# A change to a kernel

A Trainium2 kernel in raw Bass. Each change is traced through the code before it is run; then its result is given, and at the end why.

## The inputs

From the reference program:

~~~python
D_MODEL = 1024
BATCH = 1
SEQ = 256
DEPTH = 2
POOL_WINDOWS = (2, 4, 8, 16)
POOL_GROUP = 128
POOL_WIDTH = POOL_GROUP * len(POOL_WINDOWS)
ATTN_HEADS = 8
HEAD_DIM = 64
ATTN_WIDTH = ATTN_HEADS * HEAD_DIM
MOBA_BLOCK = 256
MOBA_TOPK = 3
Q_CHUNK = 64
RNN_BLOCKS = 10
RNN_BLOCK = 128
RNN_WIDTH = RNN_BLOCKS * RNN_BLOCK
RNN_CONV = 4
RG_C = 8.0
D_FF = 2816
FFN_CONV = 3
EPS = 1e-6
NEG_INF = -1e30
N_EVEN = (DEPTH + 1) // 2
N_ODD = DEPTH // 2
DEPTH_2 = 1
N_BRANCH = 4
D_MIX = D_MODEL // N_BRANCH
HEAD_A = 64
H_A = D_MIX // HEAD_A
LORA_W = 32
LORA_A = 32
LORA_V = 32
LORA_G = 64
LNX_EPS = 64e-5
CHUNK = 128
GROUP_B = 64
G_B = D_MIX // GROUP_B
CONV_K = 3
GROUP_D = 16
G_D = D_MIX // GROUP_D
N_STATE = 64
D_FF_2 = 4 * D_MODEL
LN_EPS = 1e-5
A_COLS = 3 * D_MIX + LORA_W + LORA_A + LORA_G
B_COLS = 2 * D_MIX
C_COLS = 3 * D_MIX
D_COLS = D_MIX
GATE_COLS = N_BRANCH * D_MODEL
OFF_B = A_COLS
OFF_C = OFF_B + B_COLS
OFF_D = OFF_C + C_COLS
OFF_G = OFF_D + D_COLS
def setup_inputs(seed=0):
    out = dict(first_inputs(seed))
    for name, value in second_inputs(seed + 1).items():
        if name != "x":
            out[name + "_2"] = value
    return out
def setup_inputs(seed=0):
    import zlib
    import numpy as np
    out = dict(_drawn_inputs(seed))
    spreads = {}
    factors = {'pa_q_gain': 5.107,
     'pa_k_gain': 5.546,
     'rg_conv_b': 2.992,
     'rg_b_a': 64.0,
     'rg_b_x': 47.717,
     'ffn_conv_b': 5.204,
     'rwkv_w2_2': 8.0,
     'rwkv_a0_2': 8.0,
     'rwkv_a2_2': 4.32,
     'rwkv_kk_2': 26.56,
     'rwkv_ka_2': 6.289,
     'rwkv_rk_2': 3.112,
     'rwkv_lnx_w_2': 8.0,
     'rwkv_lnx_b_2': 64.0,
     'sg_ln_w_2': 8.0,
     'sg_ln_b_2': 64.0,
     'sg_bs_2': 7.443,
     's5_a_re_2': 64.0,
     's5_a_im_2': 64.0,
     's5_b_re_2': 64.0,
     's5_b_im_2': 64.0,
     's5_c_re_2': 64.0,
     's5_c_im_2': 64.0,
     's5_log_dt_2': 64.0}
    for name, (base, spread) in spreads.items():
        noise = np.random.default_rng([zlib.crc32(name.encode()), seed]).standard_normal(out[name].shape)
        drawn = base * np.exp(spread * noise) if base else spread * noise
        out[name] = __import__('jax').numpy.asarray(drawn.astype(out[name].dtype))
    for name, factor in factors.items():
        out[name] = (out[name] * factor).astype(out[name].dtype)
    return out
~~~

## The kernel

This version passes the check below. Parts that the changes do not touch are left out, as marked.

~~~python
from contextlib import ExitStack
import concourse.bass as bass
import numpy as np
from concourse import mybir
F32 = mybir.dt.float32
F32R = mybir.dt.float32r
ALU = mybir.AluOpType
ACT = mybir.ActivationFunctionType
AX = mybir.AxisListType.X
MUL, ADD, SUB, MAX, MIN = ALU.mult, ALU.add, ALU.subtract, ALU.max, ALU.min
T = 256
TWO_PI = 6.283185307179586
# ... lines 13 to 21 left out
VOFF, NVEC = {}, 0
# ... lines 23 to 35 left out
def const_arrays():
# ... lines 37 to 44 left out
    hi = np.where(k <= q + 128, k - (q + 128), -1e34)
    c["dm"] = np.concatenate([lo, hi], 1)
    n = np.arange(1, 257)
    c["invc"] = np.tile(np.concatenate([1.0 / np.minimum(n, w) for w in (2, 4, 8, 16)]), (128, 1))
# ... lines 49 to 61 left out
    st = np.zeros((128, 4, 8))
# ... lines 63 to 65 left out
    return [np.concatenate([np.asarray(c[n], np.float32) for n, _ in names], 1) for names in (CONSTS, CONSTS2)]
def split8(nk):
# ... lines 68 to 86 stand in the diff
        for m in ms:
            k = 0
            for n in split8(nk):
                o.append((w, m, k, n))
                k += n
    ada = iter(range(24))
# ... lines 93 to 103 stand in the diff
        if m == 1:
# ... lines 105 to 119 left out
    for at in PLAN:
# ... lines 121 to 139 left out
NR, NS, AHEAD = 6, 5, 3
# ... lines 141 to 144 left out
        self.sem, self.n, self.at = sem, 0, {}
    def up(self, key, by=1):
        self.n += by
        self.at[key] = self.n
        return self.sem, by
    def alias(self, key):
        self.at[key] = self.n
    def wait_ge(self, e, key=None):
        if not Signal.dry:
            v, k = self.n if key is None else self.at[key], (id(e), id(self))
            if Signal.passed.get(k, 0) < v:
                Signal.passed[k] = v
                e.wait_ge(self.sem, v)
class Blank:
    def then_inc(self, *_):
        return self
# ... lines 161 to 164 left out
def build(nc, d, out):
    with ExitStack() as ctx:
        cnt = [0]
        def alloc(stack, name, shape, dt=F32):
            cnt[0] += 1
            return stack.enter_context(nc.sbuf_tensor(f"{name}_{cnt[0]}", shape, dt))
        def signal(name):
            return Signal(ctx.enter_context(nc.semaphore("s_" + name)))
        ps = [ctx.enter_context(nc.psum_tensor(f"ps{i}", [128, 512], F32)) for i in range(8)]
        cst = alloc(ctx, "cst", [128, NCONST])
        vec = alloc(ctx, "vec", [128, NVEC])
        x = alloc(ctx, "x", [128, 8, T])
        hh = alloc(ctx, "hh", [128, 8, T + 2], F32R)
        hl = alloc(ctx, "hl", [128, 8, T + 2], F32R)
# ... lines 179 to 183 left out
        rst = alloc(ctx, "rst", [128, T])
        sqa = alloc(ctx, "sqa", [128, T])
        sqt = alloc(ctx, "sqt", [128, 3, T])
        shw = alloc(ctx, "shw", [128, 3])
        dmy = alloc(ctx, "dmy", [128, 1])
        cosT = alloc(ctx, "cosT", [128, 8, T])
        sinT = alloc(ctx, "sinT", [128, 8, T])
# ... lines 191 to 194 left out
        sc32 = alloc(ctx, "sc32", [128, 8, 32])
        mrow = alloc(ctx, "mrow", [128, 512])
        st = ExitStack()
# ... lines 198 to 207 stand in the diff
        tb = alloc(st, "tb", [128, 16 + T])
# ... lines 209 to 217 stand in the diff
        hidl = [alloc(st, "hidl", [128, 22, T], F32R)] * 2
# ... lines 219 to 224 left out
        st = ExitStack()
# ... lines 226 to 235 left out
        st = ExitStack()
# ... lines 237 to 244 left out
        st = ExitStack()
# ... lines 246 to 254 left out
        N, NR_, MK = (alloc(s2, n, [128, 2, 4, 128]) for n in ("N", "NR", "MK"))
# ... lines 256 to 274 left out
        st = ExitStack()
# ... lines 276 to 287 left out
        X, Y, Q, NL = v4(bks), v4(ve), v4(kr), v4(al_)
        S0 = [ve[:, i, :].rearrange("p (j i) -> p j i", j=2) for i in range(4)]
# ... lines 290 to 295 stand in the diff
            n = dict(CONSTS)[name]
            return cst[:, COFF[name] + lo:COFF[name] + (n if hi is None else hi)]
        def P(name, i=0, n=1):
            return vec[:, VOFF[name] + i:VOFF[name] + i + n]
        def bc(name):
            return C(name).unsqueeze(1).to_broadcast([128, 4, 128])
        ones, blk, ident = C("ones"), C("blk"), C("ident")
        cpar = [s5p[:, n, :] for n in range(20)]
# ... lines 304 to 317 left out
        def tail(w, m, nk=8):
            return chunks(w, m, nk)[-1][0]
        gslot, turns, before, held = {}, 0, {}, [None] * 3
        for m, n in (at for at in PLAN if isinstance(at, tuple)):
            if n:
# ... lines 323 to 325 left out
                before[m, n] = held[i], held[j]
# ... lines 327 to 334 stand in the diff
        square, sum_v, sum_g, stat = signal("square"), signal("sum_dve"), signal("sum_pool"), signal("stat")
        mean, root, scaled, hhigh, hlow = (signal(n) for n in ("mean", "root", "scaled", "hhigh", "hlow"))
# ... lines 337 to 343 stand in the diff
        sv_act, sv_dve = signal("sconv_act"), signal("sconv_dve")
        sg_pe, sg_act, sg_dve = signal("sg_pe"), signal("sg_act"), signal("sg_dve")
        s5_pe, s5_act, s5_dve, s5_pool = signal("s5_pe"), signal("s5_act"), signal("s5_dve"), signal("s5_pool")
        rw_pe, rw_act, rw_dve = signal("rwkv_pe"), signal("rwkv_act"), signal("rwkv_dve")
        fin = signal("final")
        where = {}
# ... lines 350 to 353 left out
        def width(n):
# ... lines 355 to 360 stand in the diff
            freed = {}
            held = set()
            spin = [0]
            def mm(o, l, r, start=True, stop=True):
                return e.matmul(o, l, r, start=start, stop=stop)
            def take(key):
# ... lines 367 to 376 left out
            def give(key, s, ev):
                b = where[key]
                held.discard(b)
                freed[b] = s, ev
# ... lines 381 to 395 left out
            def project(w, ms, n):
                linear(w, ms, lambda k: (hh[:, k, 0:T], hl[:, k, 0:T]), 8, lambda k: hlow.wait_ge(e, (n, "scaled", k)))
# ... lines 398 to 415 left out
            def stats(n):
                p = take(("stat", n))
                (sum_g if n else sum_v).wait_ge(e, (n, 6))
                mm(p[:, 0:T], ones, sqa[:, :], True, False)
                square.wait_ge(e, (n, 7))
                mm(p[:, 0:T], ones, sqt[:, 2, :], False).then_inc(*stat.up(n))
                give(("stat", n), mean, n)
            def residual(n, w, nk, of, need, also=None):
                for ms in ([0, 1], [2], [3], [4], [5], [6], [7]) if nk == 8 else [[m] for m in range(8)]:
                    linear(w, ms, of, nk, need)
                    for m in ms:
                        give((w, m), resid, (n, m))
                        if also:
                            also(m)
# ... lines 430 to 448 left out
            def mod_turn():
                r, ada["late"] = ada["late"], None
                if r is not None:
                    p = take(("mod", r))
                    ada_act.wait_ge(e, r)
                    for q in range(4):
                        t = e.transpose(p[:, q * 128:q * 128 + 128], mrow[:, q * 128:q * 128 + 128], ident)
# ... lines 456 to 477 stand in the diff
                        at_act.wait_ge(e, ("v", 3))
                        for j in range(4):
# ... lines 480 to 540 stand in the diff
                early(n)
                for i, at in enumerate(EARLY[n]):
                    give(at, ff_dve, (l, "lift", i))
# ... lines 544 to 554 left out
                def also(m):
# ... lines 556 to 866 left out
        def scalar_program(e):
            split = [0]
            ada = [0]
            def act(o, i, func, scale=1.0, bias=0.0, acc=None):
                return e.activation(o, i, func, bias=bias, scale=scale, accum_out=acc)
# ... lines 872 to 881 left out
            def out_of(w, m, nk=8):
                through.wait_ge(e, tail(w, m, nk))
                return ps[where[w, m]][:, 0:T]
            def gather(n, m):
# ... lines 886 to 892 left out
                elif n:
                    stat.wait_ge(e, n - 1)
                act(sqt[:, 2 if m == 7 else m % 2, :], x[:, m, :], ACT.Square).then_inc(*square.up((n, m)))
                if m == 5 and n:
                    act(dmy[:, :], C("ones", 0, 1), ACT.Sqrt)
            def stats(n):
# ... lines 899 to 905 stand in the diff
                        ada_dve.wait_ge(e, "gsc")
                        sh = mod[:, 24 * (n - 4):24 * (n - 4) + 8].unsqueeze(2).to_broadcast([128, 8, 2])
                        act(hh[:, :, T:T + 2], sh, ACT.Copy).then_inc(*hhigh.up((n, "shift")))
                act(hh[:, m, 0:T], x[:, m, :], ACT.Copy, gain(n, m)).then_inc(*hhigh.up((n, m)))
            def h_tiles(n):
# ... lines 911 to 947 left out
            def s5_params():
# ... lines 949 to 963 left out
                for n in range(8):
# ... lines 965 to 967 left out
                    act(sinT[:, n, :], a, ACT.Sin, 6.283185).then_inc(*par_act.up(("sin", n)))
                    act(cosT[:, n, :], z, ACT.Sin, 6.283185).then_inc(*par_act.up(("cos", n)))
                    yield
            steps = s5_params()
            def pool_attn():
# ... lines 973 to 1044 stand in the diff
                        mod_step()
                residual(1, "pa_w_out", 8, also)
# ... lines 1047 to 1290 left out
            def relu_ffn():
# ... lines 1292 to 1296 left out
                for m in range(32):
# ... lines 1298 to 1302 left out
                    else:
                        if m > 3:
                            ff_dve.wait_ge(e, (2, "lo", m - 4))
                        act(r, out_of("ffn_w1", m), ACT.Relu).then_inc(*ff_act.up((2, "relu", m)))
                    ff_act.wait_ge(e, (2, "relu", m))
                    act(r, r, ACT.Square).then_inc(*ff_act.up((2, "sq", m)))
                    if m:
# ... lines 1310 to 1328 stand in the diff
            conv_ffn(1)
# ... lines 1330 to 1334 left out
        def vector_program(e):
            split = [0]
            ada = {"n": 0, "late": None}
            def tt(o, a, b, op):
                return e.tensor_tensor(o, a, b, op)
            def ts(o, a, s1, s2, op0, op1=None):
                return e.tensor_scalar(o, a, s1, None, op0) if s2 is None else e.tensor_scalar(o, a, s1, s2, op0, op1)
            def stt(o, a, s, b, op0, op1):
                return e.scalar_tensor_tensor(out=o, in0=a, scalar=s, in1=b, op0=op0, op1=op1)
            def low_of(lo, src, hi):
                return tt(lo, src, hi.bitcast(F32), SUB)
            def feed(c):
                while split[0] < min(c + AHEAD + 1, len(order)):
                    n = split[0]
                    split[0] += 1
                    if n in turn:
                        nk, j = order[n][3], turn[n] % NS
                        high.wait_ge(e, n)
                        low_of(wlo[j][:, 0:nk, :], ring[n % NR][:, 0:nk, :], whi[j][:, 0:nk, :]).then_inc(*low.up(n))
            def out_of(w, m, nk=8):
                through.wait_ge(e, tail(w, m, nk))
                return ps[where[w, m]][:, 0:T]
            def stats(n):
                stat.wait_ge(e, n)
                ts(rst[:, :], ps[where["stat", n]][:, 0:T], 1.0 / 1024, 1e-6, MUL, ADD).then_inc(*mean.up(n))
                root.wait_ge(e, n)
                e.reciprocal(rst[:, :], rst[:, :]).then_inc(*mean.up(("rst", n)))
# ... lines 1362 to 1386 left out
            def lift(o, n, i):
                w, m = EARLY[n][i]
                p = out_of(w, m)
                if n > 3:
                    e.tensor_copy(shw[:, i:i + 1], ps[where[w, m]][:, T:T + 1]).then_inc(*shifted.up((n, i)))
                return tt(o, p, rst[:, :], MUL)
# ... lines 1393 to 1414 left out
            def mod_step():
                n = ada["n"]
                ada["n"] += 1
                feed(number["ada_w", n, 1])
                if n % 8 == 7:
                    ada["late"] = n // 8
# ... lines 1421 to 1433 left out
            def s5_params():
# ... lines 1435 to 1495 left out
                for n in range(8):
# ... lines 1497 to 1508 left out
                    ts(z, a, 0.25, None, ADD).then_inc(*par_dve.up(("z", n)))
                    round_off(z, tmp).then_inc(*par_dve.up(("cos", n)))
                    yield
# ... lines 1512 to 1592 stand in the diff
                    if m == 0:
                        mod_step()
# ... lines 1595 to 2012 left out
            def relu_ffn():
# ... lines 2014 to 2017 left out
                def low_of_hid(m):
                    ff_act.wait_ge(e, (2, "hi", m))
                    low_of(hid2l[:, m, :], zz[:, m % 4, :], hid2h[:, m, :]).then_inc(*ff_dve.up((2, "lo", m)))
                for m in range(32):
                    feed(tail("ffn_w1", m))
                    if m:
# ... lines 2024 to 2042 stand in the diff
            conv_ffn(1)
            for _ in steps:
# ... lines 2045 to 2049 left out
            for k in range(8):
                stt(x[:, k, :], x[:, k, :], P("final_g", k), rst[:, :], MUL, MUL).then_inc(*fin.up(k))
        def gpsimd_program(e):
            def add_squares(n):
                for m in range(1, 7):
# ... lines 2055 to 2060 stand in the diff
                rg_act.wait_ge(e, ("i", m))
                e.tensor_tensor(ii[:, m, :], ii[:, m, :], xr[:, m, :], MUL).then_inc(*rg_pool.up(("ix", m)))
            add_squares(3)
            add_squares(4)
# ... lines 2065 to 2073 stand in the diff
                    if n - NR in turn:
                        low.wait_ge(e, n - NR)
                    else:
                        through.wait_ge(e, n - NR)
                if w == "rg_w_out":
                    src, dst = d[w][k], ring[i][:, :, :].rearrange("p a b -> p (a b)")
                elif w == "ada_w":
                    r, c = (m % 8) * 128, (m // 8) * 2048 + k * 1024
                    src, dst = d[w][r:r + 128, c:c + 1024], ring[i][:, :, :].rearrange("p a b -> p (a b)")
                else:
                    src, dst = d[w][m, :, k:k + nk, :], ring[i][:, 0:nk, :]
                e.dma_start(dst, src).then_inc(*landed[i].up(n, 16))
            for m in range(8):
                fin.wait_ge(e, m)
                e.dma_start(out[:, m, :], x[:, m, :]).then_inc(*x_out.up("all", 16))
# ... lines 2089 to 2095 stand in the diff
            program(Blank())
        Signal.dry, Signal.passed = False, {}
# ... lines 2098 to 2139 left out
    o["pa_w_in"] = tiles(a["pa_w_in"][0])
    o["pool_w"] = a["pa_pool_w"][0].transpose(1, 0, 2)
    o["pa_w_out"] = tiles(a["pa_w_out"][0])
    o["rg_w_in"] = tiles(a["rg_w_in"][0])
# ... lines 2144 to 2149 left out
    o["w_in"] = tiles(a["w_in_2"][0])
# ... lines 2151 to 2175 left out
~~~

## The check

Each version is built for the chip and then run in the instruction-level simulator with its race detector on. The run must end, and the outputs must be finite and agree with the reference within bounds. A version can fail by a data race, a semaphore race, a deadlock, NaN or inf, wrong values, a read of memory that it has not written, or a refusal by the build. The simulator fills memory that was never written with NaN and refuses most reads of bytes that still belong to an earlier tile.

## Change 1, to the kernel above

~~~diff
--- before.py
+++ after.py
@@ -68,19 +68,23 @@
     n = -(-nk // 8)
     return [nk // n + (i < nk % n) for i in range(n)]
 ADA_IN = ((), (2, 5, 8, 11, 14, 17, 19, 21))
-ADA_PA = (3, 4, 5, 6, 7, 8, 9)
 ADA_RG = ((5, 7, 9), (1, 3, 5, 7, 8))
 YW = ((0, 2), (2, 2), (4, 2), (6, 4))
 EARLY = [
-    [("pa_w_in", 4), ("pa_w_in", 5), ("pa_w_in", 6)],
+    [("pa_w_in", 4)],
     [("ffn_w_in0", 0), ("ffn_w_in0", 22), ("ffn_w_in0", 1)],
     [("rg_w_in", 10), ("rg_w_in", 11), ("rg_w_in", 12)],
     [("ffn_w_in1", 0), ("ffn_w_in1", 22), ("ffn_w_in1", 1)],
     [("w_in", 6), ("w_in", 2), ("w_in", 3)],
     [("ffn_w1", 0), ("ffn_w1", 1), ("ffn_w1", 2)],
 ]
-HEAD_NORMS = {8: (), 9: (), 10: (0, 1), 11: (2, 3), 12: (4,), 13: (5,), 14: (6,), 15: (7,)}
 RI = ((), (), (), (), (), (), (0, 1), (2, 3), (4, 5), (6,), (7,), (8,), (9,)) + ((),) * 7
+ATTN = [
+    4, 8, 5, 9, 6, ("N", 0), 10, ("B", 0), 7, ("S", 0), 11, ("S", 1), ("P", 0), 12, ("N", 1), ("S", 2), ("P", 1), ("T", 0),
+    13, ("B", 1), ("S", 3), ("P", 2), ("T", 1), ("A",), 14, ("S", 4), ("P", 3), ("T", 2), 15, ("S", 5), ("P", 4), ("T", 3), ("A",),
+    3, ("V",), ("S", 6), ("P", 5), ("T", 4), 2, ("O", 0), ("S", 7), ("P", 6), ("T", 5), ("A",), 1, ("O", 1), ("P", 7), ("T", 6),
+    ("A",), 0, ("T", 7), ("O", 2), ("G", 3), ("A",), ("G", 2), ("A",), ("O", 3), ("G", 1), ("A",), ("G", 0),
+]
 def weight_order():
     o = []
     def whole(w, nk, ms):
@@ -93,11 +97,10 @@
     def columns():
         n = next(ada)
         o.extend(("ada_w", n, z, 0) for z in range(2))
-    whole("pa_w_in", 8, range(4, 16))
-    for i in range(11):
-        if 1 <= i < 5:
-            whole("pa_w_in", 8, (i - 1,))
-        if i in ADA_PA:
+    for at in ATTN:
+        if isinstance(at, int):
+            whole("pa_w_in", 8, (at,))
+        elif at[0] == "A":
             columns()
     for m in range(8):
         whole("pa_w_out", 8, (m,))
@@ -198,10 +201,8 @@
         u = alloc(st, "u", [128, 4, 16 + T])
         qk = alloc(st, "qk", [128, 8, T])
         sq = alloc(st, "sq", [128, 4, T])
-        rq = alloc(st, "rq", [128, 2, T])
         vf = alloc(st, "vf", [128, 4, T])
         vt = alloc(st, "vt", [128, 2, 512])
-        pa = alloc(st, "pa", [128, 8, T])
         pah = alloc(st, "pah", [128, 8, T], F32R)
         pal = alloc(st, "pal", [128, 8, T], F32R)
         ta = alloc(st, "ta", [128, 16 + T])
@@ -209,9 +210,11 @@
         pw = alloc(st, "pw", [128, 4, 128])
         gq = alloc(st, "gq", [128, 1])
         cst2 = alloc(st, "cst2", [128, 1408])
-        L = alloc(st, "L", [128, 3, 384])
-        PT = alloc(st, "PT", [128, 3, 384])
-        sm = alloc(st, "sm", [128, 3, 8])
+        L = alloc(st, "L", [128, 8, 384])
+        PT = alloc(st, "PT", [128, 8, 384])
+        sm = alloc(st, "sm", [128, 8, 8])
+        tk = alloc(st, "tk", [128, 3, 4])
+        iv = alloc(st, "iv", [128, 2, 16])
         st.close()
         st = ExitStack()
         hidh = [alloc(st, "hidh", [128, 22, T], F32R)] * 2
@@ -290,6 +293,7 @@
         U0, SA, R, BT, o_ = fr, ld, aa, cs, fk
         fg, yb, yc, yd = (yin[:, 2 * n:2 * n + 2, :] for n in range(4))
         ga = cosT
+        dms = [a[:, :, :].rearrange("p a t -> p (a t)")[:, q * 384:q * 384 + 384] for a, q in [(cosT, q) for q in range(5)] + [(sinT, q) for q in range(3)]]
         lifted = {6: At[:, 0, :], 2: At[:, 1, :], 3: Rt[:, 0, :]}
         gt = [sqa[:, :], sqt[:, 2, :], rst[:, :]]
         def C(name, lo=0, hi=None):
@@ -327,8 +331,8 @@
                 held[i] = ("sum", m, n)
                 if n == 3:
                     held[j] = ("both", m)
-        xin = [signal(f"x_in{m}") for m in range(8)]
-        vecs_in, ones_in, consts_in, pool_in = (signal(n) for n in ("vecs_in", "ones_in", "consts_in", "pool_in"))
+        xin = [signal(f"x_in{m}") for m in range(2)]
+        gains_in, vecs_in, ones_in, consts_in, pool_in = (signal(n) for n in ("gains_in", "vecs_in", "ones_in", "consts_in", "pool_in"))
         wab_in, lora_in, s5_in, sg_in, x_out = (signal(n) for n in ("wab_in", "lora_in", "s5_in", "sg_in", "x_out"))
         landed = [signal(f"landed{i}") for i in range(NR)]
         high, low, through = signal("high"), signal("low"), signal("through")
@@ -337,7 +341,7 @@
         modded, resid, plain, shifted = signal("modded"), signal("resid"), signal("plain"), signal("shifted")
         ada_pe, ada_act, ada_dve = signal("ada_pe"), signal("ada_act"), signal("ada_dve")
         par_act, par_dve = signal("s5par_act"), signal("s5par_dve")
-        at_pe, at_act, at_dve = signal("attn_pe"), signal("attn_act"), signal("attn_dve")
+        at_pe, at_act, at_dve, at_pool = signal("attn_pe"), signal("attn_act"), signal("attn_dve"), signal("attn_pool")
         ff_act, ff_dve = signal("ffn_act"), signal("ffn_dve")
         rg_pe, rg_act, rg_dve, rg_pool = signal("rg_pe"), signal("rg_act"), signal("rg_dve"), signal("rg_pool")
         mx_act, mx_dve = signal("mix_act"), signal("mix_dve")
@@ -355,6 +359,9 @@
             return T + 2 if n > 3 else T
         def first(n):
             return chunks(*EARLY[n][0], 8)[0][0]
+        def qk_tile(c):
+            j = c % 4
+            return c - 4, j // 2, 2 * (j % 2) + (c > 7)
         def pair(a, b):
             return lambda k: (a[:, k, :], b[:, k, :])
         def tensor_program(e):
@@ -456,22 +463,48 @@
                     t.then_inc(*ada_pe.up(r))
                     give(("mod", r), ada_dve, ("mod", r))
             def pool_attn():
-                def head_norm(i):
-                    p = take(("hn", i))
-                    at_act.wait_ge(e, ("sq", i))
-                    mm(p[:, 0:T], blk, sq[:, i % 4, :]).then_inc(*at_pe.up(("hn", i)))
-                    give(("hn", i), at_dve, ("hm", i))
-                    if i > 2:
-                        give(("pa_w_in", 4 + i), at_dve, ("qk", i))
-                early(0)
-                for i in range(3):
-                    give(("pa_w_in", 4 + i), at_dve, ("lift", i))
-                for ms in ([7, 8], [9], [10], [11], [12], [13], [14], [15]):
-                    project("pa_w_in", ms, 0)
-                    for i in HEAD_NORMS[ms[-1]]:
-                        head_norm(i)
-                    if ms[0] > 11:
-                        give(("pa_w_in", ms[0]), at_act, ("v", ms[0] - 12))
+                def column(c):
+                    linear("pa_w_in", [c], pair(hh[:, :, 0:T], hl[:, :, 0:T]), 8, lambda k: hlow.wait_ge(e, (0, k)))
+                    if c < 4:
+                        give(("pa_w_in", c), at_dve, ("u", c))
+                    elif c < 12:
+                        give(("pa_w_in", c), at_act, ("qk", c - 4))
+                    else:
+                        give(("pa_w_in", c), at_act, ("v", c - 12))
+                    if c == 8:
+                        row_stats()
+                def row_stats():
+                    p = take(("stat", 0))
+                    sum_v.wait_ge(e, (0, 6))
+                    square.wait_ge(e, (0, 7))
+                    mm(p[:, 0:T], ones, sqa[:, :], True, False)
+                    mm(p[:, 0:T], ones, sqt[:, 2, :], False)
+                    for z in range(2):
+                        zs = slice(z * 128, z * 128 + 128)
+                        mm(p[:, T + 2 * z:T + 2 * z + 2], sqa[:, zs], ones[:, 0:2], True, False)
+                        t = mm(p[:, T + 2 * z:T + 2 * z + 2], sqt[:, 2, zs], ones[:, 0:2], False)
+                    t.then_inc(*stat.up(0))
+                    give(("stat", 0), at_dve, "var")
+                def sums(g):
+                    p = take(("n", g))
+                    for j in range(2):
+                        for c in (4, 8):
+                            c += 2 * g + j
+                            a = qk_tile(c)[2]
+                            at_act.wait_ge(e, ("sq", c))
+                            for z in range(2):
+                                t = mm(p[:, z * 8 + 2 * a:z * 8 + 2 * a + 2], sq[:, a, z * 128:z * 128 + 128], blk[:, 0:128:64])
+                    t.then_inc(*at_pe.up(("n", g)))
+                    give(("n", g), at_dve, ("hm", g))
+                def spread(g):
+                    p = take(("b", g))
+                    at_dve.wait_ge(e, ("iv", g))
+                    for j in range(2):
+                        for z in range(2):
+                            a = z * 8 + 4 * j + 2
+                            t = mm(p[:, j * T + z * 128:j * T + z * 128 + 128], iv[:, g, a:a + 2].unsqueeze(2).to_broadcast([128, 2, 64]), ident)
+                    t.then_inc(*at_pe.up(("b", g)))
+                    give(("b", g), at_dve, ("k", 2 * g + 1))
                 def values():
                     for z in range(2):
                         p = take(("vt", z))
@@ -480,61 +513,50 @@
                             t = e.transpose(p[:, j * 128:j * 128 + 128], vf[:, j, z * 128:z * 128 + 128], ident)
                         t.then_inc(*at_pe.up(("vt", z)))
                         give(("vt", z), at_act, ("vt", z))
-                def pool(g):
-                    project("pa_w_in", [g], 0)
-                    give(("pa_w_in", g), at_act, ("u", g))
                 def pool_out(g):
                     p = take(("po", g))
-                    at_dve.wait_ge(e, ("pool", g))
+                    at_pool.wait_ge(e, ("pool", g))
                     pool_in.wait_ge(e, "all")
                     mm(p[:, 0:T], pw[:, g, :], vf[:, g, :]).then_inc(*at_pe.up(("po", g)))
-                    give(("po", g), at_act, ("pa", g))
+                    give(("po", g), at_dve, ("pal", g))
                 def scores(hd):
                     j, r = hd // 2, 64 * (hd % 2)
                     p = take(("s", hd))
                     qh, kh = qk[r:r + 64, j, :], qk[r:r + 64, 4 + j, :]
-                    at_dve.wait_ge(e, ("qk", 7))
+                    at_act.wait_ge(e, ("qk", j))
+                    at_dve.wait_ge(e, ("k", j))
                     mm(p[:, 0:128], qh[:, 0:128], kh[:, 0:128])
                     mm(p[:, 128:384], qh[:, 128:256], kh).then_inc(*at_pe.up(("s", hd)))
                     give(("s", hd), at_dve, ("L", hd))
                 def turn_p(hd):
-                    z = hd % 3
                     p = take(("t", hd))
                     at_dve.wait_ge(e, ("P", hd))
                     for n in range(3):
-                        t = e.transpose(p[:, n * 128:(n + 1) * 128], L[:, z, n * 128:(n + 1) * 128], ident)
+                        t = e.transpose(p[:, n * 128:(n + 1) * 128], L[:, hd, n * 128:(n + 1) * 128], ident)
                     t.then_inc(*at_pe.up(("t", hd)))
                     give(("t", hd), at_act, ("PT", hd))
-                def values_of(hd):
-                    r, z = 64 * (hd % 2), hd % 3
-                    o = take(("o", hd))[r:r + 64, :]
+                def values_of(j):
+                    p = take(("o", j))
                     at_act.wait_ge(e, ("vt", 1))
-                    at_act.wait_ge(e, ("PT", hd))
-                    mm(o[:, 0:256], vt[:, 0, hd * 64:hd * 64 + 64], PT[:, z, 0:256], True, False)
-                    mm(o[:, 128:256], vt[:, 1, hd * 64:hd * 64 + 64], PT[:, z, 256:384], False).then_inc(*at_pe.up(("o", hd)))
-                    give(("o", hd), at_dve, ("o", hd))
-                for i in range(11):
-                    if i == 1:
-                        values()
-                    if i < 8:
-                        scores(i)
-                    if 1 <= i < 5:
-                        pool(i - 1)
-                    if 1 <= i < 9:
-                        turn_p(i - 1)
-                    if 2 <= i < 6:
-                        pool_out(i - 2)
-                    if 2 <= i < 10:
-                        values_of(i - 2)
-                    if i in ADA_PA:
-                        mod_step()
+                    for v in range(2):
+                        hd = 2 * j + v
+                        o = p[64 * v:64 * v + 64, :]
+                        at_act.wait_ge(e, ("PT", hd))
+                        mm(o[:, 0:256], vt[:, 0, hd * 64:hd * 64 + 64], PT[:, hd, 0:256], True, False)
+                        t = mm(o[:, 128:256], vt[:, 1, hd * 64:hd * 64 + 64], PT[:, hd, 256:384], False)
+                    t.then_inc(*at_pe.up(("o", j)))
+                    give(("o", j), at_dve, ("pal", 4 + j))
+                part = {"N": sums, "B": spread, "S": scores, "P": lambda hd: None, "T": turn_p, "V": values, "O": values_of, "G": pool_out, "A": mod_step}
+                for at in ATTN:
+                    if isinstance(at, int):
+                        column(at)
+                    else:
+                        part[at[0]](*at[1:])
                 def also(m):
                     mod_turn()
                     if m == 0:
                         mod_step()
-                def need(k):
-                    at_dve.wait_ge(e, ("pal", k) if k < 4 else ("al", 2 * (k - 4) + 1))
-                residual(1, "pa_w_out", 8, pair(pah, pal), need, also)
+                residual(1, "pa_w_out", 8, pair(pah, pal), lambda k: at_dve.wait_ge(e, ("pal", k)), also)
             def conv_ffn(l):
                 w = f"ffn_w_in{l}"
                 n = 2 * l + 1
@@ -899,7 +921,7 @@
                 mean.wait_ge(e, n)
                 act(rst[:, :], rst[:, :], ACT.Sqrt).then_inc(*root.up(n))
             def high_of_h(n, m):
-                last_h = {1: ("pa_w_in", 3), 2: ("ffn_w_in0", 43), 3: ("rg_w_in", 9), 4: ("ffn_w_in1", 43), 5: ("w_in", 26)}
+                last_h = {1: ("pa_w_in", 0), 2: ("ffn_w_in0", 43), 3: ("rg_w_in", 9), 4: ("ffn_w_in1", 43), 5: ("w_in", 26)}
                 if n and m == 0:
                     through.wait_ge(e, tail(*last_h[n]))
                     if n > 3:
@@ -973,72 +995,50 @@
                 e.dma_start(cst2[:, :], d["cst2"]).then_inc(*pool_in.up("invc", 16))
                 e.dma_start(pw[:, :, :], d["pool_w"]).then_inc(*pool_in.up("all", 16))
                 e.dma_start(cst[:, 384:], d["cst"][:, 384:]).then_inc(*consts_in.up("all", 16))
-                def head_norm(i):
-                    r = rq[:, i % 2, :]
-                    at_dve.wait_ge(e, ("hm", i))
-                    act(r, r, ACT.Sqrt).then_inc(*at_act.up(("hr", i)))
-                def square_of(i):
-                    if i > 3:
-                        at_pe.wait_ge(e, ("hn", i - 4))
-                    if i < 3:
-                        at_dve.wait_ge(e, ("lift", i))
-                    src = qk[:, i, :] if i < 3 else out_of("pa_w_in", 4 + i)
-                    act(sq[:, i % 4, :], src, ACT.Square).then_inc(*at_act.up(("sq", i)))
-                h_tiles(0)
-                for i in range(3):
-                    square_of(i)
-                for ms in ([7, 8], [9], [10], [11], [12], [13], [14], [15]):
-                    feed(tail("pa_w_in", ms[-1]))
-                    for m in ms:
-                        if m < 12:
-                            square_of(m - 4)
-                    for i in HEAD_NORMS[ms[-1]]:
-                        head_norm(i)
-                    if ms[0] > 11:
-                        act(vf[:, ms[0] - 12, :], out_of("pa_w_in", ms[0]), ACT.Copy).then_inc(*at_act.up(("v", ms[0] - 12)))
+                def column(c):
+                    feed(tail("pa_w_in", c))
+                    if 3 < c < 12:
+                        g, a = qk_tile(c)[1:]
+                        if g:
+                            at_pe.wait_ge(e, ("n", 0))
+                        act(sq[:, a, :], out_of("pa_w_in", c), ACT.Square).then_inc(*at_act.up(("sq", c)))
+                        at_dve.wait_ge(e, "gq")
+                        act(qk[:, c - 4, :], out_of("pa_w_in", c), ACT.Copy, gq[:, :] if c < 8 else P("k_gain")).then_inc(*at_act.up(("qk", c - 4)))
+                    elif c > 11:
+                        act(vf[:, c - 12, :], out_of("pa_w_in", c), ACT.Copy).then_inc(*at_act.up(("v", c - 12)))
+                    if c == 8:
+                        stats(0)
+                        act(tk[:, 1, :], tk[:, 0, :], ACT.Sqrt).then_inc(*at_act.up("root"))
+                def sums(g):
+                    at_dve.wait_ge(e, ("hm", g))
+                    act(iv[:, g, :], iv[:, g, :], ACT.Sqrt).then_inc(*at_act.up(("hr", g)))
+                    if g == 0:
+                        act(cpar[15], P("c", 0, 8), ACT.Sigmoid).then_inc(*ada_act.up("sig"))
                 def values():
                     for z in range(2):
+                        at_dve.wait_ge(e, "tk")
                         at_pe.wait_ge(e, ("vt", z))
-                        act(vt[:, z, :], ps[where["vt", z]][:, :], ACT.Copy).then_inc(*at_act.up(("vt", z)))
+                        act(vt[:, z, :], ps[where["vt", z]][:, :], ACT.Copy, tk[:, 1, 2 * z:2 * z + 1]).then_inc(*at_act.up(("vt", z)))
                 def scores(hd):
-                    z = hd % 3
-                    s = sm[:, z, :]
+                    s = sm[:, hd, :]
                     at_dve.wait_ge(e, ("max", hd))
-                    act(L[:, z, 0:128], L[:, z, 0:128], ACT.Exp, bias=s[:, 0:1], acc=s[:, 2:3])
-                    act(L[:, z, 128:384], L[:, z, 128:384], ACT.Exp, bias=s[:, 1:2], acc=s[:, 3:4]).then_inc(*at_act.up(("exp", hd)))
-                def pool(g):
-                    feed(tail("pa_w_in", g))
-                    act(u[:, g, 16:], out_of("pa_w_in", g), ACT.Copy).then_inc(*at_act.up(("u", g)))
+                    act(L[:, hd, 0:128], L[:, hd, 0:128], ACT.Exp, bias=s[:, 0:1], acc=s[:, 2:3])
+                    act(L[:, hd, 128:384], L[:, hd, 128:384], ACT.Exp, bias=s[:, 1:2], acc=s[:, 3:4]).then_inc(*at_act.up(("exp", hd)))
                 def turn_p(hd):
-                    z = hd % 3
                     at_pe.wait_ge(e, ("t", hd))
-                    if hd > 2:
-                        at_pe.wait_ge(e, ("o", hd - 3))
-                    act(PT[:, z, :], ps[where["t", hd]][:, 0:384], ACT.Copy).then_inc(*at_act.up(("PT", hd)))
+                    act(PT[:, hd, :], ps[where["t", hd]][:, 0:384], ACT.Copy).then_inc(*at_act.up(("PT", hd)))
                 def pool_out(g):
                     at_pe.wait_ge(e, ("po", g))
-                    act(pa[:, g, :], ps[where["po", g]][:, 0:T], ACT.Copy, P("pool_scale", g)).then_inc(*at_act.up(("pa", g)))
-                    at_act.wait_ge(e, ("pa", g))
-                    act(pah[:, g, :], pa[:, g, :], ACT.Copy).then_inc(*at_act.up(("pah", g)))
-                def values_of(hd):
-                    j, r = 4 + hd // 2, 64 * (hd % 2)
-                    at_dve.wait_ge(e, ("o", hd))
-                    act(pah[r:r + 64, j, :], pa[r:r + 64, j, :], ACT.Copy).then_inc(*at_act.up(("ah", hd)))
-                for i in range(11):
-                    if i == 1:
-                        values()
-                    if i < 8:
-                        scores(i)
-                    if 1 <= i < 5:
-                        pool(i - 1)
-                    if 1 <= i < 9:
-                        turn_p(i - 1)
-                    if 2 <= i < 6:
-                        pool_out(i - 2)
-                    if 2 <= i < 10:
-                        values_of(i - 2)
-                    if i in ADA_PA:
-                        mod_step()
+                    act(pah[:, g, :], ps[where["po", g]][:, 0:T], ACT.Copy, P("pool_scale", g)).then_inc(*at_act.up(("pah", g)))
+                def values_of(j):
+                    at_pe.wait_ge(e, ("o", j))
+                    act(pah[:, 4 + j, :], ps[where["o", j]][:, 0:T], ACT.Copy).then_inc(*at_act.up(("pah", 4 + j)))
+                part = {"N": sums, "B": lambda g: None, "S": scores, "P": lambda hd: None, "T": turn_p, "V": values, "O": values_of, "G": pool_out, "A": mod_step}
+                for at in ATTN:
+                    if isinstance(at, int):
+                        column(at)
+                    else:
+                        part[at[0]](*at[1:])
                 def also(m):
                     next(steps, None)
                     if m == 0:
@@ -1310,19 +1310,25 @@
                         high_of(m - 1)
                 high_of(31)
                 residual(6, "ffn_w2", 32)
+            e.dma_start(vec[:, 0:32], d["vec"][:, 0:32]).then_inc(*gains_in.up("all", 16))
             e.dma_start(cst[:, 0:384], d["cst"][:, 0:384]).then_inc(*ones_in.up("all", 16))
-            vecs_in.wait_ge(e, "all")
+            e.dma_start(vec[:, 32:], d["vec"][:, 32:]).then_inc(*vecs_in.up("all", 16))
+            at_dve.wait_ge(e, "dummy")
+            act(dmy[:, :], dmy[:, :], ACT.Sqrt).then_inc(*at_act.up("dummy"))
+            gains_in.wait_ge(e, "all")
             for m in range(8):
-                xin[m].wait_ge(e, m)
+                xin[m // 4].wait_ge(e, m // 4)
                 high_of_h(0, m)
-            feed(-4)
+                if m == 3:
+                    feed(-4)
+            feed(-3)
             for m in range(4):
                 gather(0, m)
             feed(-2)
             for m in range(4, 8):
                 gather(0, m)
             feed(first(0))
-            act(cpar[15], P("c", 0, 8), ACT.Sigmoid).then_inc(*ada_act.up("sig"))
+            vecs_in.wait_ge(e, "all")
             pool_attn()
             conv_ffn(0)
             rglru()
@@ -1512,81 +1518,74 @@
                 par_act.wait_ge(e, ("cos", 7))
             steps = s5_params()
             def pool_attn():
-                e.memset(u[:, :, 0:16], 0.0)
-                e.memset(ta[:, 0:16], 0.0)
-                e.memset(tb[:, 0:16], 0.0).then_inc(*at_dve.up("zeros"))
                 ts(gq[:, :], P("q_gain"), 0.125, None, MUL).then_inc(*at_dve.up("gq"))
-                def head_norm(i):
-                    r = rq[:, i % 2, :]
-                    at_pe.wait_ge(e, ("hn", i))
-                    if i > 1:
-                        at_dve.wait_ge(e, ("qk", i - 2))
-                    ts(r, ps[where["hn", i]][:, 0:T], 1.0 / 64, 1e-6, MUL, ADD).then_inc(*at_dve.up(("hm", i)))
-                    at_act.wait_ge(e, ("hr", i))
-                    e.reciprocal(r, r).then_inc(*at_dve.up(("hi", i)))
+                def column(c):
+                    feed(tail("pa_w_in", c))
+                    if c < 4:
+                        mean.wait_ge(e, ("rst", 0))
+                        tt(u[:, c, 16:], out_of("pa_w_in", c), rst[:, :], MUL).then_inc(*at_dve.up(("u", c)))
+                    if c == 8:
+                        row_stats()
+                def row_stats():
+                    p = ps[where["stat", 0]]
+                    stat.wait_ge(e, 0)
+                    ts(rst[:, :], p[:, 0:T], 1.0 / 1024, 1e-6, MUL, ADD).then_inc(*mean.up(0))
+                    ts(tk[:, 0, :], p[:, T:T + 4], 1.0 / 1024, 1e-6, MUL, ADD).then_inc(*at_dve.up("var"))
                     at_dve.wait_ge(e)
-                    p = qk[:, i, :] if i < 3 else out_of("pa_w_in", 4 + i)
-                    stt(qk[:, i, :], p, gq[:, :] if i < 4 else P("k_gain"), r, MUL, MUL).then_inc(*at_dve.up(("qk", i)))
-                h_tiles(0)
-                for i in range(3):
-                    lift(qk[:, i, :], 0, i).then_inc(*at_dve.up(("lift", i)))
-                for ms in ([7, 8], [9], [10], [11], [12], [13], [14], [15]):
-                    feed(tail("pa_w_in", ms[-1]))
-                    for i in HEAD_NORMS[ms[-1]]:
-                        head_norm(i)
-                def pool(g):
-                    feed(tail("pa_w_in", g))
-                    cur = u[:, g, :]
-                    at_act.wait_ge(e, ("u", g))
-                    for w in range(g + 1):
-                        s = 1 << w
-                        nxt = (ta, tb)[w % 2]
-                        at_dve.wait_ge(e)
-                        tt(nxt[:, 16:], cur[:, 16:], cur[:, 16 - s:16 + T - s], ADD).then_inc(*at_dve.up(("sum", g, w)))
-                        cur = nxt
-                    pool_in.wait_ge(e, "all")
+                    ts(tk[:, 2, :], tk[:, 0, :], 1e-6, None, MUL).then_inc(*at_dve.up("eps"))
+                    root.wait_ge(e, 0)
+                    e.reciprocal(rst[:, :], rst[:, :]).then_inc(*mean.up(("rst", 0)))
+                    at_act.wait_ge(e, "root")
+                    e.reciprocal(tk[:, 1, :], tk[:, 1, :]).then_inc(*at_dve.up("tk"))
+                def sums(g):
+                    at_pe.wait_ge(e, ("n", g))
+                    at_dve.wait_ge(e, "eps")
+                    for z in range(2):
+                        t = ts(iv[:, g, z * 8:z * 8 + 8], ps[where["n", g]][:, z * 8:z * 8 + 8], 1.0 / 64, tk[:, 2, 2 * z:2 * z + 1], MUL, ADD)
+                    t.then_inc(*at_dve.up(("hm", g)))
+                    at_act.wait_ge(e, ("hr", g))
+                    e.reciprocal(iv[:, g, :], iv[:, g, :]).then_inc(*at_dve.up(("iv", g)))
+                    if g == 0:
+                        ada_act.wait_ge(e, "sig")
+                        tt(cpar[15], cpar[15], P("c", 0, 8), MUL).then_inc(*ada_dve.up("silu"))
+                        ada_dve.wait_ge(e)
+                        e.tensor_copy(sc32[:, :, :], cpar[15].unsqueeze(2).to_broadcast([128, 8, 32])).then_inc(*ada_dve.up("sc32"))
+                def spread(g):
+                    at_pe.wait_ge(e, ("b", g))
+                    for v in range(2):
+                        j = 2 * g + v
+                        at_act.wait_ge(e, ("qk", 4 + j))
+                        tt(qk[:, 4 + j, :], ps[where["b", g]][:, v * T:v * T + T], qk[:, 4 + j, :], MUL).then_inc(*at_dve.up(("k", j)))
+                def scores(hd):
+                    s, p = sm[:, hd, :], ps[where["s", hd]]
+                    g, a = hd // 4, 4 * (hd // 2 % 2) + hd % 2
+                    at_pool.wait_ge(e, ("dm", hd))
+                    at_dve.wait_ge(e, ("iv", g))
+                    at_pe.wait_ge(e, ("s", hd))
+                    stt(L[:, hd, 0:128], p[:, 0:128], iv[:, g, a:a + 1], dms[hd][:, 0:128], MUL, ADD)
+                    stt(L[:, hd, 128:384], p[:, 128:384], iv[:, g, 8 + a:9 + a], dms[hd][:, 128:384], MUL, ADD).then_inc(*at_dve.up(("L", hd)))
                     at_dve.wait_ge(e)
-                    tt(cur[:, 16:], cur[:, 16:], cst2[:, 384 + g * T:384 + (g + 1) * T], MUL).then_inc(*at_dve.up(("mean", g)))
-                    at_dve.wait_ge(e)
-                    at_act.wait_ge(e, ("vt", 1))
-                    tt(vf[:, g, :], cur[:, 16:], u[:, g, 16:], SUB).then_inc(*at_dve.up(("pool", g)))
-                def scores(hd):
-                    z = hd % 3
-                    s = sm[:, z, :]
-                    slope = 2.0 ** (-8.0 * (hd + 1) / 8)
-                    at_pe.wait_ge(e, ("s", hd))
-                    pool_in.wait_ge(e, "all")
-                    if hd > 2:
-                        at_pe.wait_ge(e, ("t", hd - 3))
-                    stt(L[:, z, :], cst2[:, 0:384], slope, ps[where["s", hd]][:, 0:384], MUL, ADD).then_inc(*at_dve.up(("L", hd)))
-                    at_dve.wait_ge(e)
-                    e.tensor_reduce(s[:, 0:1], L[:, z, 0:128], AX, MAX, negate=True)
-                    e.tensor_reduce(s[:, 1:2], L[:, z, 128:384], AX, MAX, negate=True).then_inc(*at_dve.up(("max", hd)))
+                    e.tensor_reduce(s[:, 0:1], L[:, hd, 0:128], AX, MAX, negate=True)
+                    e.tensor_reduce(s[:, 1:2], L[:, hd, 128:384], AX, MAX, negate=True).then_inc(*at_dve.up(("max", hd)))
+                def softmax(hd):
+                    s = sm[:, hd, :]
                     at_act.wait_ge(e, ("exp", hd))
                     e.reciprocal(s[:, 4:6], s[:, 2:4]).then_inc(*at_dve.up(("inv", hd)))
                     at_dve.wait_ge(e)
-                    ts(L[:, z, 0:128], L[:, z, 0:128], s[:, 4:5], None, MUL)
-                    ts(L[:, z, 128:384], L[:, z, 128:384], s[:, 5:6], None, MUL).then_inc(*at_dve.up(("P", hd)))
+                    ts(L[:, hd, 0:128], L[:, hd, 0:128], s[:, 4:5], None, MUL)
+                    ts(L[:, hd, 128:384], L[:, hd, 128:384], s[:, 5:6], None, MUL).then_inc(*at_dve.up(("P", hd)))
                 def pool_out(g):
                     at_act.wait_ge(e, ("pah", g))
-                    low_of(pal[:, g, :], pa[:, g, :], pah[:, g, :]).then_inc(*at_dve.up(("pal", g)))
-                def values_of(hd):
-                    j, r = 4 + hd // 2, 64 * (hd % 2)
-                    at_pe.wait_ge(e, ("o", hd))
-                    e.tensor_copy(pa[r:r + 64, j, :], ps[where["o", hd]][r:r + 64, 0:256]).then_inc(*at_dve.up(("o", hd)))
-                    at_act.wait_ge(e, ("ah", hd))
-                    low_of(pal[r:r + 64, j, :], pa[r:r + 64, j, :], pah[r:r + 64, j, :]).then_inc(*at_dve.up(("al", hd)))
-                for i in range(11):
-                    if i < 8:
-                        scores(i)
-                    if 1 <= i < 5:
-                        pool(i - 1)
-                    if 2 <= i < 6:
-                        pool_out(i - 2)
-                    if 2 <= i < 10:
-                        values_of(i - 2)
-                    if i in ADA_PA:
-                        mod_step()
+                    stt(pal[:, g, :], ps[where["po", g]][:, 0:T], P("pool_scale", g), pah[:, g, :].bitcast(F32), MUL, SUB).then_inc(*at_dve.up(("pal", g)))
+                def values_of(j):
+                    at_act.wait_ge(e, ("pah", 4 + j))
+                    low_of(pal[:, 4 + j, :], ps[where["o", j]][:, 0:T], pah[:, 4 + j, :]).then_inc(*at_dve.up(("pal", 4 + j)))
+                part = {"N": sums, "B": spread, "S": scores, "P": softmax, "T": lambda hd: None, "V": lambda: None, "O": values_of, "G": pool_out, "A": mod_step}
+                for at in ATTN:
+                    if isinstance(at, int):
+                        column(at)
+                    else:
+                        part[at[0]](*at[1:])
                 def also(m):
                     next(steps, None)
                     mod_turn()
@@ -2024,19 +2023,19 @@
                         low_of_hid(m - 1)
                 low_of_hid(31)
                 residual(6, "ffn_w2", 32)
-            vecs_in.wait_ge(e, "all")
+            e.memset(dmy[:, :], 1.0).then_inc(*at_dve.up("dummy"))
+            gains_in.wait_ge(e, "all")
             for m in range(8):
                 low_of_h(0, m)
-            feed(-3)
+                if m == 3:
+                    feed(-3)
+            feed(-2)
             for m in range(1, 7):
                 add_squares(0, m)
                 if m == 2:
                     feed(-1)
             feed(first(0))
-            ada_act.wait_ge(e, "sig")
-            tt(cpar[15], cpar[15], P("c", 0, 8), MUL).then_inc(*ada_dve.up("silu"))
-            ada_dve.wait_ge(e)
-            e.tensor_copy(sc32[:, :, :], cpar[15].unsqueeze(2).to_broadcast([128, 8, 32])).then_inc(*ada_dve.up("sc32"))
+            vecs_in.wait_ge(e, "all")
             pool_attn()
             conv_ffn(0)
             rglru()
@@ -2055,6 +2054,28 @@
                     square.wait_ge(e, (n, m))
                     sum_g.wait_ge(e)
                     e.tensor_tensor(sqa[:, :], sqa[:, :], sqt[:, m % 2, :], ADD).then_inc(*sum_g.up((n, m)))
+            def pooled(g):
+                cur = u[:, g, :]
+                at_dve.wait_ge(e, ("u", g))
+                for w in range(g + 1):
+                    s = 1 << w
+                    nxt = (ta, tb)[w % 2]
+                    at_pool.wait_ge(e)
+                    e.tensor_tensor(nxt[:, 16:], cur[:, 16:], cur[:, 16 - s:16 + T - s], ADD).then_inc(*at_pool.up(("sum", g, w)))
+                    cur = nxt
+                at_pool.wait_ge(e)
+                e.tensor_tensor(cur[:, 16:], cur[:, 16:], cst2[:, 384 + g * T:384 + (g + 1) * T], MUL).then_inc(*at_pool.up(("mean", g)))
+                at_pool.wait_ge(e)
+                at_pe.wait_ge(e, ("vt", 1))
+                e.tensor_tensor(vf[:, g, :], cur[:, 16:], u[:, g, 16:], SUB).then_inc(*at_pool.up(("pool", g)))
+            e.memset(u[:, :, 0:16], 0.0)
+            e.memset(ta[:, 0:16], 0.0)
+            e.memset(tb[:, 0:16], 0.0).then_inc(*at_pool.up("zeros"))
+            pool_in.wait_ge(e, "invc")
+            for hd in range(8):
+                e.tensor_scalar(dms[hd], cst2[:, 0:384], 2.0 ** -(hd + 1), None, MUL).then_inc(*at_pool.up(("dm", hd)))
+            for g in (3, 2, 1, 0):
+                pooled(g)
             add_squares(1)
             add_squares(2)
             for m in range(10):
@@ -2065,9 +2086,8 @@
             add_squares(5)
             add_squares(6)
         def sync_program(e):
-            e.dma_start(vec[:, :], d["vec"]).then_inc(*vecs_in.up("all", 16))
-            for m in range(8):
-                e.dma_start(x[:, m, :], d["xT"][:, m, :]).then_inc(*xin[m].up(m, 16))
+            for m in range(2):
+                e.dma_start(x[:, 4 * m:4 * m + 4, :], d["xT"][:, 4 * m:4 * m + 4, :]).then_inc(*xin[m].up(m, 16))
             for n, (w, m, k, nk) in enumerate(order):
                 i = n % NR
                 if n >= NR:
@@ -2089,7 +2109,7 @@
             x_out.wait_ge(e, "all")
         signals = (*xin, *landed, vecs_in, ones_in, consts_in, pool_in, wab_in, lora_in, s5_in, sg_in, x_out, high, low, through,
                    square, sum_v, sum_g, stat, mean, root, scaled, hhigh, hlow, modded, resid, plain, shifted, ada_pe, ada_act, ada_dve,
-                   par_act, par_dve, at_pe, at_act, at_dve, ff_act, ff_dve, rg_pe, rg_act, rg_dve, rg_pool, mx_act, mx_dve,
+                   par_act, par_dve, at_pe, at_act, at_dve, at_pool, gains_in, ff_act, ff_dve, rg_pe, rg_act, rg_dve, rg_pool, mx_act, mx_dve,
                    sv_act, sv_dve, sg_pe, sg_act, sg_dve, s5_pe, s5_act, s5_dve, s5_pool, rw_pe, rw_act, rw_dve, fin)
         Signal.dry = True
         for program in (tensor_program, vector_program, scalar_program, gpsimd_program, sync_program):
~~~

### Trace

1. The hunks, in order:
 - Schedule: `EARLY[0]` shrinks to column 4. `ATTN` replaces `ADA_PA` and `HEAD_NORMS`, and `weight_order` follows it.
 - Buffers: `rq` and `pa` go; `L`, `PT`, `sm` get 8 slots; `tk [128,3,4]` and `iv [128,2,16]` are new. `dms` is eight 384-wide views of `cosT` and `sinT`.
 - Signals: two `xin`, plus `gains_in` and `at_pool`.
 - Tensor: `column`, `row_stats`, `sums`, `spread`, `scores`, `values_of(j)`.
 - Scalar: new columns, square roots of `tk` and `iv`, vt scaling, split vec DMA.
 - Vector: `row_stats`, `sums`, `spread`, `scores`, `softmax`.
 - GpSimd: memsets, eight `dms` writes after `pool_in.wait_ge(e, "invc")`, `pooled`.
 - Sync: x in two DMAs.

2. Schedule against weight order. `weight_order` and the three engines all iterate the same `ATTN`, with `columns()` at each `("A",)`. There are seven `("A",)` entries: one before 3, and one each after T5, T6, G3, G2, O3 and G1. `ADA_PA` had seven entries too, so the column count is kept.

3. Space. In bytes per partition, L and PT each grow by 5·384·4 = 7680, sm by 160; tk and iv add 48 and 128. `rq` (2048) and `pa` (8192) go. The net is +5456 in one scope of a union, and the whole total cannot be formed from the printed lines.

4. Index run of the head norms. `qk_tile(4)` = (0,0,0), `qk_tile(8)` = (4,0,1), `qk_tile(5)` = (1,0,2), `qk_tile(9)` = (5,0,3). In `sums(0)` the outputs at `z*8+2a` put q of pair j at 4j and k at 4j+2. `spread` reads `z*8+4j+2`; `scores` uses `a = 4*(hd//2%2)+hd%2`, and 8+a for the second row block. For hd=7: g=1, a=5, and 8+a=13, below 16. These agree.

5. Is the unnormalised RMS formula right? `tk[:,0]` is var+1e-6, and `tk[:,2]` is 1e-6 times that. Adding it to mean(q²) equals eps divided by rstd², so q times the inverse root matches. V gets `tk[:, 1, 2*z:2*z+1]`, per token on partitions, which is the layout after the transpose.

6. PSUM groups in `row_stats`: [0:256] starts and accumulates fully before [256:258] starts, then [258:260]. Each `start` clears bits, not data, in the bank, as the Trainium skill's PSUM page states; each earlier group is closed, so no sum is lost. In `values_of`, head v writes partitions 64v to 64v+63, which are other quadrants.

7. sq slots: could column 6 (a=0) overwrite sq before it is summed? Scalar waits `("n", 0)`. Tensor runs column 6 and then `sums(0)`, which needs squares of 4, 8, 5 and 9, all issued earlier on scalar, and `feed` for column 6 precedes scalar's wait. No cycle.

8. The DMA signal newly waited on. Scalar issues:
 `e.dma_start(cst2[:, :], d["cst2"]).then_inc(*pool_in.up("invc", 16))`
 `e.dma_start(pw[:, :, :], d["pool_w"]).then_inc(*pool_in.up("all", 16))`
 with no wait between them. "invc" is value 16, "all" is 32. The printed earlier readers wait for "all", where only both complete transfers reach 32. The new GpSimd line `pool_in.wait_ge(e, "invc")` waits for 16. Can other increments meet it? The Trainium skill's DMA page says each transfer's engines finish independently, that completion is not FIFO per issuing engine, and that two DMAs in flight on one semaphore can fill each other's count. So some engines of pw plus some of cst2 reach 16 while part of cst2 is missing. The next instruction reads `cst2[:, 0:384]` for `dms`, and `pooled` reads `cst2[:, 384:...]` with no further pool_in wait. This is a wait different increments can meet. By contrast, `gains_in` and `vecs_in` are separate semaphores, as are both `xin`.

9. `dms` lifetime. Views reach 5·384 = 1920 of 2048 elements in cosT. Vector reads after `at_pool.wait_ge(e, ("dm", hd))`. Later sin/cos writes come from `steps`, started in `also`, after all scores in vector's order; the waits just before those writes are left out.

10. Row statistics across engines. Vector issues `ts(rst...)...then_inc(*mean.up(0))`, then `ts(tk[:, 0, :], ...).then_inc(*at_dve.up("var"))`. Scalar at c==8 runs `stats(0)`, which waits only `mean.wait_ge(e, n)`, takes the root of rst, then `act(tk[:, 1, :], tk[:, 0, :], ACT.Sqrt)`. Does any scalar wait reach "var"? Its latest at_dve wait is "gq", issued earlier than "var". The mean increment belongs to the instruction before the tk write. So the read of `tk[:,0,:]` is unordered with its write: a second fault, a data race, though the rst root before it usually gives vector time to finish.

11. The rest of `tk`: the in-place reciprocal waits `at_act` "root"; `values` waits "tk"; `sums` waits "eps". These hold.

12. GpSimd pooling: `at_dve.wait_ge(e, ("u", g))`, then a self-wait before each sum. The halo memsets are on the same queue with the "zeros" increment, covered by `at_pool.wait_ge(e)`. vf is overwritten only after `at_pe` `("vt", 1)`. `pool_out` waits `("pool", g)`. Order 3,2,1,0 matches columns and G entries, with no cycle seen.

13. Operand legality: GpSimd touches SBUF only. Each new vector `stt` has one PSUM tensor input, with the scalar pointers in SBUF. The broadcast stationary in `spread` has 128 columns, and the strided `blk` operand has two.

14. Weighing. Two faults stand. The "invc" wait is passed near the start of the attention block; the tk read comes only after column 8 and the row statistics. Both lack an ordering whatever the timing, and the shared-semaphore wait is met first. The forecast is a semaphore race on `pool_in`; should the detector take same-queue transfers as ordered, the tk data race would be reported instead.

Verdict before the run: it fails with a semaphore race (chance of passing: 4 in 100).

### Result

The version was refused by the build.

~~~text
AssertionError: matmul: the stationary operand (lhsT) lowers to [[32, 128], [1, 2], [0, 64]], which must be a [K, M] pattern with exactly one free dimension (got 3 dims including the partition dim); slice or rearrange lhsT so its free dims merge (the compiler back end: "RHS AP can only have one free dimension")
  line 876, in tensor_program: pool_attn()
  line 554, in pool_attn: part[at[0]](*at[1:])
  line 505, in spread: t = mm(p[:, j * T + z * 128:j * T + z * 128 + 128], iv[:, g, a:a + 2].unsqueeze(2).to_broadcast([128, 2, 64]), ident)
  line 372, in mm: return e.matmul(o, l, r, start=start, stop=stop)
~~~

## Trying a fix

The build refuses the stationary operand in `spread`. `iv[:, g, a:a + 2].unsqueeze(2).to_broadcast([128, 2, 64])` lowers to `[[32, 128], [1, 2], [0, 64]]`: 128 partitions with a row of 2·16 = 32 elements, then a step of 1 over two heads and a step of 0 over 64 copies. These two free dimensions cannot merge. Step 13 counted its 128 columns, not its dimensions. The change introduced this operand in its new `spread`. A repair has to give each stationary operand one free dimension and still put head v on partitions 64v to 64v+63. One matmul per head does so, in the form `values_of` uses, without another buffer. The refusal also hid the faults of steps 8 and 10: GpSimd needs both `pool_in` transfers counted, and scalar needs "var" before it reads `tk`.

~~~diff
--- before.py
+++ after.py
@@ -503,5 +503,7 @@
                         for z in range(2):
                             a = z * 8 + 4 * j + 2
-                            t = mm(p[:, j * T + z * 128:j * T + z * 128 + 128], iv[:, g, a:a + 2].unsqueeze(2).to_broadcast([128, 2, 64]), ident)
+                            for v in range(2):
+                                o = p[64 * v:64 * v + 64, j * T + z * 128:j * T + z * 128 + 128]
+                                t = mm(o, iv[:, g, a + v:a + v + 1].to_broadcast([128, 64]), ident)
                     t.then_inc(*at_pe.up(("b", g)))
                     give(("b", g), at_dve, ("k", 2 * g + 1))
@@ -1009,4 +1011,5 @@
                     if c == 8:
                         stats(0)
+                        at_dve.wait_ge(e, "var")
                         act(tk[:, 1, :], tk[:, 0, :], ACT.Sqrt).then_inc(*at_act.up("root"))
                 def sums(g):
@@ -2072,5 +2075,5 @@
             e.memset(ta[:, 0:16], 0.0)
             e.memset(tb[:, 0:16], 0.0).then_inc(*at_pool.up("zeros"))
-            pool_in.wait_ge(e, "invc")
+            pool_in.wait_ge(e, "all")
             for hd in range(8):
                 e.tensor_scalar(dms[hd], cst2[:, 0:384], 2.0 ** -(hd + 1), None, MUL).then_inc(*at_pool.up(("dm", hd)))
~~~

Each operand becomes 128 partitions by 64 columns at step 0, one free dimension. Eight matmuls replace four, and the single increment stays on the last. The two heads write different quadrants. The wait for "all" counts both transfers, and "var" follows without needing scalar, so neither wait adds a cycle. No buffer is added. The risks are a rule against a zero step in the stationary operand and a further fault in engine programs that were not yet built or run. Chance of passing: 72 in 100.

The patched version passed the check.

The run confirms that the build takes the two 64-column operands with a step of 0, and the patched version passed; it was not run on a chip. The patch cures the fault and keeps the new schedule. Neither new wait was tested alone: "var" orders the `tk` read, while "all" gives up overlap between the `pw` transfer and the `dms` writes, which a separate semaphore for `cst2` would keep. The printed lines show no further place to mend.

## Why change 1 failed

These two free dimensions, of 2 and 64 elements, merge only if the outer step equals the inner step times the inner count. Here that is 1 against 0·64 = 0. The limit of one free dimension comes from the message. Before the change nothing in the printed head norms needed it: they multiplied by `blk` itself, `mm(p[:, 0:T], blk, sq[:, i % 4, :])`, and no broadcast stood as the stationary operand.

On a chip. The build refuses this version, so no program exists and nothing reaches a chip.

The trace in hindsight. Step 13 went wrong. It passed `spread` on its 128 columns and did not write out the steps, which follow from the printed slice and `to_broadcast`. Step 14's forecast failed with it, since a refusal by the build precedes any simulated race.

Steps 8 and 10 are well argued from the printed lines, but neither fault was run in the failing version. In step 8, an increment of `pw` is ordered neither after GpSimd's wait nor after the increments of `cst2` that the wait should count. In step 10, scalar's root of `tk` follows no vector increment later than that of "mean", and vector issues its write of `tk[:, 0, :]` after the instruction that carries it. The patched version orders both. Step 14's claim that the shared-semaphore wait is met first is likewise not run.

Step 2 counts the seven `("A",)` entries rightly but places one wrongly: none follows O3 directly, and the one after T1 is missed. Step 3's +5456 bytes checks: 15360 + 160 + 48 + 128 − 10240.

To carry over. When a change gives a matmul a broadcast or sliced stationary operand, write out its [step, count] pairs and check that the free dimensions merge into one; a right column count is not enough.
